# A change to a kernel

A Trainium2 kernel in raw Bass. Each change is traced through the code before it is run; then its result is given, and at the end why.

## The inputs

From the reference program:

~~~python
D_MODEL = 2048
BATCH = 1
SEQ = 256
DEPTH = 2
N_MEM = 256
MEM_HEADS = 4
MEM_HEAD_DIM = 128
MEM_WIDTH = MEM_HEADS * MEM_HEAD_DIM
MIX_WIDTH = D_MODEL
TOKEN_WIDTH = MIX_WIDTH - MEM_WIDTH
POOL_GROUPS = 4
POOL_WINDOWS = (2, 4, 8, 16)
POOL_GROUP_DIM = TOKEN_WIDTH // POOL_GROUPS
MLA_HEADS = 12
QK_NOPE_DIM = 128
QK_ROPE_DIM = 64
V_HEAD_DIM = 128
Q_LORA_RANK = 512
KV_LORA_RANK = 512
ROPE_THETA = 10000.0
Q_BLOCK = 128
MLA_SCALE = (QK_NOPE_DIM + QK_ROPE_DIM) ** -0.5
MLA_IN_WIDTH = Q_LORA_RANK + KV_LORA_RANK + QK_ROPE_DIM + MEM_WIDTH
MLA_OUT_WIDTH = MLA_HEADS * V_HEAD_DIM + MEM_WIDTH
D_FF = 5632
CONV_WIDTH = 3
N_POOL_LAYERS = (DEPTH + 1) // 2
N_MLA_LAYERS = DEPTH // 2
ALPHA = (2 * DEPTH) ** 0.25
BETA = (8 * DEPTH) ** -0.25
LN_EPS = 1e-5
RMS_EPS = 1e-6
kernel_name = "hybrid_pool_mla_memory_encoder"
~~~

The reference program's inputs, by name, type and shape:

~~~text
x: float32 [1, 256, 2048]
mem: float32 [1, 256, 2048]
positions: int32 [1, 256]
pool_w_in: float32 [1, 2048, 2048]
pool_group_w: float32 [1, 4, 384, 384]
pool_scale: float32 [1, 1536]
pool_w_out: float32 [1, 2048, 2048]
mla_w_in: float32 [1, 2048, 1600]
mla_q_norm_g: float32 [1, 512]
mla_kv_norm_g: float32 [1, 512]
mla_w_uq: float32 [1, 512, 2304]
mla_w_uk: float32 [1, 512, 1536]
mla_w_uv: float32 [1, 512, 1536]
mla_w_out: float32 [1, 2048, 2048]
mem_w_kv: float32 [2, 2048, 1024]
ln1_g: float32 [2, 2048]
ln1_b: float32 [2, 2048]
ln2_g: float32 [2, 2048]
ln2_b: float32 [2, 2048]
ffn_w_up: float32 [2, 2048, 11264]
ffn_conv_w: float32 [2, 3, 11264]
ffn_conv_b: float32 [2, 11264]
ffn_w_down: float32 [2, 5632, 2048]
~~~

## The kernel

This version passes the check below. Parts that the changes do not touch are left out, as marked.

~~~python
from contextlib import ExitStack
import concourse.bass as bass
from concourse import mybir
P = 128
F32 = mybir.dt.float32
F32R = mybir.dt.float32r
I32 = mybir.dt.int32
ALU = mybir.AluOpType
ACT = mybir.ActivationFunctionType
AX_X = mybir.AxisListType.X
RING = 4
UNIT = 1024
BANK = 512
HEAD = 128
ROPE = 64
WINDOWS = (2, 4, 8, 16)
PAD = 8
MAGIC = 1.5 * 2.0 ** 23
TWO_PI_PARTS = (6.28125, 1.9350051879882812e-03, 3.0199159819e-07)
class Steps:
    def __init__(self, engine, sem):
        self.engine, self.sem, self.n, self.turn = engine, sem, 0, 0
    def done(self, instruction):
        instruction.then_inc(self.sem, 1)
        self.n += 1
        return self.n
    def wait(self, n=None):
        self.engine.wait_ge(self.sem, (self.n if n is None else n) + self.turn)
    def loop(self, i, per_turn):
        self.first, self.per_turn = self.n, per_turn
        self.turn = i * per_turn
    def end_loop(self, turns):
        assert self.n - self.first == self.per_turn, (self.n - self.first, self.per_turn)
        self.turn = 0
        self.n = self.first + self.per_turn * turns
def encoder_trunk(nc, x, mem, positions, pool_w_in, pool_group_w, pool_scale, pool_w_out, mla_w_in,
                  mla_q_norm_g, mla_kv_norm_g, mla_w_uq, mla_w_uk, mla_w_uv, mla_w_out, mem_w_kv,
                  ln1_g, ln1_b, ln2_g, ln2_b, ffn_w_up, ffn_conv_w, ffn_conv_b, ffn_w_down, inv_freq, out):
    _, S, D = x.shape
    DEPTH = ffn_w_up.shape[0]
    FF = ffn_w_down.shape[1]
    KC = D // P
    FC = FF // P
    TB = S // P
    MEM_HEADS = mem_w_kv.shape[2] // (2 * HEAD)
    MLA_HEADS = mla_w_uk.shape[2] // HEAD
    QL = mla_w_uq.shape[1]
    LC = QL // P
    POOL_CH = D - MEM_HEADS * HEAD
    POOL_CHUNKS = POOL_CH // P
    GC = POOL_CHUNKS // len(WINDOWS)
    ALPHA = (2 * DEPTH) ** 0.25
    MEM_SCALE = HEAD ** -0.5
    MLA_SCALE = (HEAD + ROPE) ** -0.5
    assert (S, D, DEPTH, FC, MEM_HEADS, MLA_HEADS, LC) == (256, 2048, 2, 44, 4, 12, 4)
    UG = KC // 2
    DG = FC // 2
    FG = FC // 4
    U_IN0 = 2 * UG
    U_K = [0, U_IN0 + 4 * UG]
    U_GW = U_K[1] + UG
    U_OUT = [U_GW + 6, 0]
    U_V = [UG, U_OUT[0] + 4 * UG]
    U_UP = [U_V[1] + UG, 0]
    U_DOWN = [U_UP[0] + 2 * FG * UG, 0]
    U_IN1 = U_DOWN[0] + 4 * DG
    U_UQ = U_IN1 + 3 * UG + 2
    U_QR = U_UQ + 6
    U_UK = U_QR + 3
    U_UV = U_UK + 6
# ... lines 71 to 73 left out
    U_END = U_DOWN[1] + 4 * DG
    G_IN0, G_GW, G_OUT0 = 2, 7, 10
    G_K, G_V = [0, 6], [1, G_OUT0 + 4]
# ... lines 77 to 79 left out
    G_UQ = G_IN1 + 4
    G_QR = G_UQ + 3
    G_UK = G_QR + 2
    G_UV = G_UK + 3
    G_OUT1 = G_UV + 3
    G_OUT = [G_OUT0, G_OUT1]
    G_UP = [G_UP0, G_OUT1 + 4]
    G_DOWN = [G_DOWN0, G_OUT1 + 4 + 2 * FG]
    H_K, H_IN0 = [0, 5], 1
    H_GW = H_K[1] + 1
    H_OUT = [H_GW + 3, 0]
    H_UP = [H_OUT[0] + 3, 0]
    H_DOWN = [H_UP[0] + 2 * FG, 0]
    H_IN1 = H_DOWN[0] + 3
    H_UQ = H_IN1 + 4
    H_QR = H_UQ + 3
    H_UK = H_QR + 2
# ... lines 97 to 99 left out
    kv_scratch = nc.dram_tensor("kv_scratch", (P, 8 * S), F32, kind="Internal").ap()
    with ExitStack() as ctx:
        def sb(name, shape, dt=F32):
            return ctx.enter_context(nc.sbuf_tensor(name, shape, dt))
        def sem(name):
            return ctx.enter_context(nc.semaphore(name))
# ... lines 106 to 108 left out
        res = sb("res", [P, KC, S])
        KB = 1024
# ... lines 111 to 114 left out
        XY = base0
        AR = XY + KC * 2 * S * 4
        TR = AR + FC * 2 * S * 4
        assert nc.sbuf_base == TR + 3088 * 4, (nc.sbuf_base, TR)
        def at(name, shape, offset, dt=F32):
            return nc.alloc_sbuf_tensor_at(name, shape, dt, offset=offset)
        xy = at("xy", [P, KC, 2 * S], XY, F32R)
        act_hl = at("act_hl", [P, FC, 2 * S], AR, F32R)
        first_half = [at(f"first_half{k}", [P, 4, S], o) for k, o in ((0, AR + 32 * KB), (1, XY), (2, AR), (3, XY))]
# ... lines 124 to 137 left out
        u_pad = at("u_pad", [P, POOL_CHUNKS, S + 2 * PAD], AR + 32 * KB)
        win = [at(f"win{k}", [P, GC, S + 2 * PAD], TR + KB + 3264 * k) for k in range(2)]
        y_pool = [at(f"y_pool{k}", [P, 4, S], AR + (32 + 4 * k) * KB) for k in range(2)]
        pooled = at("pooled", [P, POOL_CHUNKS, 2 * S], AR + 65 * KB, F32R)
        qn_hl = at("qn_hl", [P, LC, 2 * S], AR, F32R)
        kvn_hl = at("kvn_hl", [P, LC, 2 * S], AR + 8 * KB, F32R)
        latent = at("latent", [P, LC, S], AR + 16 * KB)
        latent_sq = at("latent_sq", [P, LC, S], AR + 20 * KB)
        k_rope = at("k_rope", [P, 1, S], AR + 24 * KB)
        k_swap = at("k_swap", [P, 1, S], AR + 25 * KB)
        q_rope = at("q_rope", [P, MLA_HEADS // 2, S], AR + 26 * KB)
        q_swap = at("q_swap", [P, MLA_HEADS // 2, S], AR + 32 * KB)
        q_nope = at("q_nope", [P, MLA_HEADS, S], AR + 38 * KB)
        k_nope = at("k_nope", [P, MLA_HEADS, S], AR + 50 * KB)
        v_mla = at("v_mla", [P, TB, MLA_HEADS * HEAD], AR + 62 * KB)
        kv_back = at("kv_back", [P, 2, 4 * S], AR + 78 * KB)
        out_rows = at("out_rows", [P, TB, D], AR)
        h_pad = at("h_pad", [P, 4, S + 2], TR)
        gate = at("gate", [P, 4, S], TR + 4128)
        val = at("val", [P, 4, S], TR + 4128 + 4 * KB)
        probs = [at(f"probs{k}", [P, TB, S], TR + KB + 2 * KB * k) for k in range(3)]
        probs_t = [at(f"probs_t{k}", [P, TB, S], TR + 7 * KB + 2 * KB * k) for k in range(2)]
        soft = at("soft", [P, 4, 2 * 16], TR + 11 * KB)
        shift, mean, var, std, rstd, mean_rstd, fold_a = [at(n, [P, S], TR + KB * k) for k, n in enumerate(
            ["shift", "mean", "var", "std", "rstd", "mean_rstd", "fold_a"])]
        fold_b = at("fold_b", [P, 2, S], TR + 7 * KB)
        conv_col = sb("conv_col", [P, DEPTH, 4, 2 * FC])
        ln_col = sb("ln_col", [P, 4, DEPTH, KC])
        misc_col = sb("misc_col", [P, POOL_CHUNKS + 2 * LC])
        ident = sb("ident", [P, P])
        ones = sb("ones", [P, P])
        cos_t = sb("cos_t", [P, 1, S])
        sin_t = sb("sin_t", [P, 1, S])
        sign = sb("sign", [P, 1])
        freq = sb("freq", [P, 1])
        eps = sb("eps", [P, 1])
        inv_count = sb("inv_count", [P, len(WINDOWS), S])
        sqrt_warm = sb("sqrt_warm", [P, 1])
        silu_warm = sb("silu_warm", [P, 1])
        ps = ctx.enter_context(nc.psum_tensor("ps", [P, 8, BANK], F32))
        raw_landed = [sem(f"raw_landed{s}") for s in range(RING)]
        hi_ready = sem("hi_ready")
        lo_ready = sem("lo_ready")
# ... lines 181 to 192 left out
        x_hi = sem("x_hi")
        x_ready = sem("x_ready")
# ... lines 195 to 223 left out
        var_ready = sem("var_ready")
        std_ready = sem("std_ready")
        normed = sem("normed")
        affine = sem("affine")
# ... lines 228 to 251 left out
        def bank_set(g):
            return (g % 2) * 4
        def first_cols(g, nb=4):
            return ps[:, bank_set(g):bank_set(g) + nb, 0:S]
        def second_cols(g, nb=4):
            return ps[:, bank_set(g):bank_set(g) + nb, S:2 * S]
        def stat_banks(k):
            b = bank_set(LN_AT[k][4]) + 2
            return b, b + 1
        def head_bank(l, kind, n):
            n = {"scores": n % 3, "turned": 3 + n % 3, "out": 6 + n % 2}[kind]
            return (n + 4 * (1 - l)) % 8
        def wide(t, n):
            return t.to_broadcast([P, n, S])
        LN_AT = [(0, 0, U_OUT[0], UG, G_OUT[0], H_OUT[0]), (0, 1, U_DOWN[0], DG, G_DOWN[0], H_DOWN[0]),
                 (1, 0, U_OUT[1], UG, G_OUT[1], H_OUT[1]), (1, 1, U_DOWN[1], DG, G_DOWN[1], H_DOWN[1])]
        OUT_TURN = POOL_CHUNKS // 2
        PIECES = [(c, 1) for c in range(4)] + [(c, 2) for c in range(4, KC, 2)]
        NP = len(PIECES)
        U_NEXT = [U_V[1], U_IN1, U_UP[1], U_END]
        def pieces_in(j):
            return sum(c <= 2 * j + 1 for c, _ in PIECES)
        def splits_after(k, p):
            if k == 0:
                return min(U_NEXT[0] + RING + 2 + p, U_UP[0] + RING + 2)
            return U_NEXT[k] + min(PIECES[p][0] // 2, RING + 2 if k != 1 else KC)
        HEADS = [[("mem", h) for h in range(MEM_HEADS)],
                 [("mem", h) for h in range(MEM_HEADS)] + [("mla", h) for h in range(MLA_HEADS)]]
        HEAD0 = [0, MEM_HEADS]
        def y_chunk(l, n):
            kind, h = HEADS[l][n]
            return POOL_CHUNKS + h if kind == "mem" else h
        def n_loads(u):
            if U_QR <= u < U_QR + 3:
                return LC
            return 2 if U_GW <= u < U_GW + 6 or U_IN1 + 2 * UG <= u < U_IN1 + 2 * UG + 2 or U_UQ <= u < U_QR else 1
        def landed(u):
            return 16 * sum(n_loads(v) for v in range(u % RING, u + 1, RING))
        @block.sync
        def _(sp):
            def load(u, src, turn=0):
                s = u % RING
                if u >= RING:
                    sp.wait_ge(lo_ready, u - RING + 1 + turn)
                sp.dma_start(raw[:, s, :].rearrange("p (a b) -> p a b", a=2), src).then_inc(raw_landed[s], 16)
            def load_parts(u, parts):
                s = u % RING
                assert len(parts) == n_loads(u)
                sp.wait_ge(lo_ready, u - RING + 1)
                for cols, n, src in parts:
                    if cols is None:
                        dst = raw[:, s, :].rearrange("p (c w) -> p c w", c=8)[:, :, n * ROPE:(n + 1) * ROPE]
                    else:
                        dst = raw[:, s, cols].rearrange("p (a b) -> p a b", a=n)
                    sp.dma_start(dst, src).then_inc(raw_landed[s], 16)
            def rows(w):
                return w.rearrange("(c p) n -> p c n", p=P)
            def load_groups(u0, w, cols, n_units, first=0):
                for g, c in enumerate(cols):
                    for j in range(n_units):
                        r = 2 * ((j + first) % n_units)
                        load(u0 + g * n_units + j, rows(w)[:, r:r + 2, c:c + 512])
            def load_group_loop(u0, w, n_groups, n_units):
                with sp.Fori(0, n_groups // 2) as i:
                    for g in range(2):
                        for j in range(n_units):
                            load(u0 + g * n_units + j,
                                 rows(w)[:, 2 * j:2 * j + 2,
                                         bass.ds(i * 1024 + g * 512, 512)],
                                 i * (2 * n_units))
# ... lines 322 to 353 left out
            def load_ffn(l):
                with sp.Fori(0, FG) as i:
                    for h in range(2):
                        for j in range(UG):
                            load(U_UP[l] + h * UG + j,
                                 rows(ffn_w_up[l])[:, 2 * j:2 * j + 2, bass.ds(i * 512 + h * FF, 512)], i * (2 * UG))
                load_group_loop(U_DOWN[l], ffn_w_down[l], 4, DG)
# ... lines 361 to 405 left out
            def skip(n):
                state[0] = n
            return to, skip
        @block.scalar
        def _(act):
            step = Steps(act, act_step)
            def split(u, turn, turn16):
                s = u % RING
                act.wait_ge(raw_landed[s], landed(u) + turn16)
                if u >= RING:
                    act.wait_ge(units_done, u - RING + 1 + turn)
                act.activation(w_hi[:, s, :], raw[:, s, :], ACT.Copy).then_inc(hi_ready, 1)
            split_to, skip_to = walk(act, split)
            def half_out(e, g, dst, nb=4):
                split_to(e + RING)
                act.wait_ge(units_done, e)
                act.activation(dst, first_cols(g, nb), ACT.Copy).then_inc(halves, 1)
            for j in range(KC // 2):
                act.wait_ge(mem_turned, j + 1)
                act.activation(mem_hl[:, 2 * j:2 * j + 2, 0:S], ps[:, j, :].rearrange("p (a b) -> p a b", a=2),
                               ACT.Copy).then_inc(mem_hi, 1)
            split_to(RING)
            act.wait_ge(trig, 1)
# ... lines 429 to 431 left out
            def memory_keys(l):
                half_out(U_K[l] + UG, G_K[l], kv_mem[l][:, 0, :].rearrange("p (a b) -> p a b", a=4))
            memory_keys(0)
            split_to(U_IN0 + RING)
            for j in range(KC // 2):
                act.wait_ge(x_turned, j + 1)
                bank = ps[:, j % 4, :].rearrange("p (a b) -> p a b", a=2)
                act.activation(res[:, 2 * j:2 * j + 2, :], bank, ACT.Copy)
                act.activation(xy[:, 2 * j:2 * j + 2, 0:S], bank, ACT.Copy).then_inc(x_hi, 1)
            def attention(l):
                heads, h0 = HEADS[l], HEAD0[l]
                n = len(heads)
                for s in range(n + 3):
                    if s < n:
# ... lines 446 to 449 left out
                        for t in range(TB):
                            ins = act.activation(probs[s % 3][:, t, :], ps[:, head_bank(l, "scores", s), t * S:(t + 1) * S], ACT.Exp,
                                                 bias=soft[:, 1, 2 * s + t:2 * s + t + 1], scale=scale,
                                                 accum_out=soft[:, 2, 2 * s + t:2 * s + t + 1])
                        ins.then_inc(exps, 1)
                    if 2 <= s < n + 2:
                        h = s - 2
                        act.wait_ge(probs_turned, h0 + h + 1)
                        if h >= 2:
                            act.wait_ge(heads_out, h0 + h - 1)
                        act.activation(probs_t[h % 2][:].rearrange("p a b -> p (a b)"),
                                       ps[:, head_bank(l, "turned", h), :], ACT.Copy).then_inc(probs_t_ready, 1)
                    if s >= 3:
                        h = s - 3
                        act.wait_ge(heads_out, h0 + h + 1)
                        act.activation(xy[:, y_chunk(l, h), 0:S], ps[:, head_bank(l, "out", h), 0:S],
                                       ACT.Copy).then_inc(y_hi, 1)
            def layer_norm(k):
                l, which, u0, n_units, g0, _ = LN_AT[k]
                for g in range(3):
                    if g:
                        act.wait_ge(evacuated, g0 + g)
                    half_out(u0 + (g + 1) * n_units, g0 + g, first_half[k][:])
                    if g == 1:
                        act.wait_ge(stat_done, 3 * k + 1)
                        act.activation(shift[:], ps[:, stat_banks(k)[0], 0:S], ACT.Copy, scale=1.0 / 512) \
                            .then_inc(shift_ready, 1)
                        for gg, dst in ((0, sum_dd[k]), (1, squares[k])):
                            act.wait_ge(shifted, 4 * k + gg + 1)
                            act.activation(dst[:], res[:, 4 * gg:4 * gg + 4, :], ACT.Square).then_inc(squared, 1)
                    if g == 2:
                        act.wait_ge(sq_used, 2 * k + 1)
                        act.wait_ge(evacuated, g0 + 3)
                        act.activation(squares[k][:], res[:, 8:12, :], ACT.Square).then_inc(squared, 1)
                step.wait()
                step.done(act.activation(sqrt_warm[:], eps[:], ACT.Sqrt))
                split_to(u0 + 4 * n_units + RING - 1)
                act.wait_ge(sq_used, 2 * k + 2)
                for h in range(2):
                    act.wait_ge(shifted, 4 * k + 3 + h)
                    act.activation(squares[k][:, 2 * h:2 * h + 2, :], res[:, 12 + 2 * h:14 + 2 * h, :],
                                   ACT.Square).then_inc(squared, 1)
                split_to(u0 + 4 * n_units + RING + (k == 0))
                act.wait_ge(var_ready, k + 1)
                act.activation(std[:], var[:], ACT.Sqrt, bias=eps[:, 0:1]).then_inc(std_ready, 1)
                if k == 0:
                    split_to(U_NEXT[0] + RING + 2)
                for p, (c0, n) in enumerate(PIECES):
                    act.wait_ge(normed, NP * k + p + 1)
                    for c in range(c0, c0 + n):
                        ins = act.activation(res[:, c, :], res[:, c, :], ACT.Identity,
                                             scale=ln_col[:, 2 * which, l, c:c + 1],
                                             bias=ln_col[:, 2 * which + 1, l, c:c + 1])
                        if k < 3:
                            step.done(ins)
                    if k < 3:
                        step.wait()
                        act.activation(xy[:, c0:c0 + n, 0:S], res[:, c0:c0 + n, :], ACT.Copy).then_inc(x_hi, 1)
                        split_to(splits_after(k, p))
                    else:
                        ins.then_inc(affine, 1)
            def ffn(l):
                u0 = U_UP[l]
                A = RING + 2
                split_to(u0 + A)
                act.wait_ge(pad_zero, l + 1)
                act.activation(silu_warm[:], eps[:], ACT.Silu)
                with act.Fori(0, FG) as i:
                    def ahead(a, b):
                        for j in range(a, b):
                            split(u0 + j, i * (2 * UG), i * (2 * UG // RING * 16))
                    ahead(A, UG + RING)
                    act.wait_ge(units_done, i * (2 * UG) + (u0 + UG))
                    act.activation(h_pad[:, :, 1:S + 1], first_cols(G_UP[l]), ACT.Copy).then_inc(halves, 1)
                    ahead(UG + RING, UG + A + 4)
                    act.wait_ge(conv_gate, i + (FG * l + 1))
                    act.activation(gate[:], gate[:], ACT.Silu).then_inc(silu_done, 1)
                    ahead(UG + A + 4, 2 * UG + RING)
                    act.wait_ge(units_done, i * (2 * UG) + (u0 + 2 * UG))
                    act.activation(h_pad[:, :, 1:S + 1], first_cols(G_UP[l] + 1), ACT.Copy).then_inc(halves, 1)
                    ahead(2 * UG + RING, 2 * UG + A)
                    act.wait_ge(product, i + (FG * l + 1))
                    act.wait_ge(kv_saved, 16)
                    act.activation(act_hl[:, bass.ds(i * 4, 4), 0:S], val[:], ACT.Copy).then_inc(act_hi, 1)
                skip_to(u0 + A + 2 * FG * UG)
            half_out(U_IN0 + UG, G_IN0, q_mem[0][:])
# ... lines 536 to 538 left out
            for k in range(len(WINDOWS)):
# ... lines 540 to 543 left out
                act.activation(pooled[:, GC * k:GC * k + GC, 0:S], u_pad[:, GC * k:GC * k + GC, PAD:PAD + S],
                               ACT.Copy).then_inc(pool_hi, 1)
            attention(0)
            for g in range(3):
# ... lines 548 to 555 left out
                act.wait_ge(evacuated, G_GW + g + 1)
                act.activation(xy[:, 4 * g:4 * g + 4, 0:S], y_pool[g % 2][:], ACT.Copy).then_inc(pool_y_hi, 1)
            layer_norm(0)
            act.wait_ge(evacuated, G_V[1] + 1)
# ... lines 560 to 562 left out
            def latent_norm(n, e, g, gains):
# ... lines 564 to 569 left out
                act.wait_ge(lat_var, n + 1)
                act.activation(std[:], var[:], ACT.Sqrt).then_inc(lat_std, 1)
                split_to(e + RING + 2)
                act.wait_ge(lat_normed, n + 1)
# ... lines 574 to 576 left out
                step.wait()
                act.activation((qn_hl, kvn_hl)[n][:, :, 0:S], latent[:], ACT.Copy).then_inc(lat_hi, 1)
            def swap_halves(g, src, dst, quarters=range(4)):
                act.wait_ge(evacuated, g + 1)
                for q in quarters:
                    r, w = 32 * (q ^ 1), 32 * q
                    ins = act.activation(dst[w:w + 32, :, :], src[r:r + 32, :, :], ACT.Copy)
                ins.then_inc(swapped, 1)
# ... lines 585 to 603 left out
            for j in range(KC // 2):
                act.wait_ge(final_turned, j + 1)
                act.activation(out_rows[:, :, 2 * j * P:(2 * j + 2) * P],
                               ps[:, j, :].rearrange("p (t b) -> p t b", t=2), ACT.Copy).then_inc(out_copied, 1)
        @block.vector
        def _(dve):
            step = Steps(dve, dve_step)
            def split(u, turn, turn16):
                s = u % RING
                dve.wait_ge(hi_ready, u + 1 + turn)
                dve.tensor_tensor(w_lo[:, s, :], raw[:, s, :], w_hi[:, s, :], ALU.subtract).then_inc(lo_ready, 1)
            split_to, skip_to = walk(dve, split)
            def add_half(e, g, h, dst, nb=4):
                split_to(e + RING)
                dve.wait_ge(halves, h + 1)
                dve.tensor_tensor(dst, dst, second_cols(g, nb), ALU.add).then_inc(evacuated, 1)
            def rows_out(e, g, dst):
                split_to(e + RING)
                dve.wait_ge(units_done, e)
                b = bank_set(g)
                dve.tensor_copy(dst, ps[:, b:b + TB, :]).then_inc(evacuated, 1)
            for j in range(KC // 2):
                dve.wait_ge(mem_hi, j + 1)
                dve.tensor_tensor(mem_hl[:, 2 * j:2 * j + 2, S:2 * S], ps[:, j, :].rearrange("p (a b) -> p a b", a=2),
                                  mem_hl[:, 2 * j:2 * j + 2, 0:S], ALU.subtract).then_inc(mem_ready, 1)
            split_to(RING)
            dve.wait_ge(pos_landed, 32)
# ... lines 631 to 648 left out
            step.wait()
            dve.tensor_scalar(angle[:], angle[:], sign[:, 0:1], None, ALU.mult).then_inc(trig, 1)
            dve.tensor_scalar(turns[:], turns[:], -1.0, 1.5707964, ALU.mult, ALU.add).then_inc(trig, 1)
            def heads_of(t):
                return t.rearrange("p (a b) -> p a b", a=4)
            def memory_keys(l):
                add_half(U_K[l] + UG, G_K[l], H_K[l], heads_of(kv_mem[l][:, 0, :]))
            def memory_values(l):
                rows_out(U_V[l] + UG, G_V[l], kv_mem[l][:, 1, :].rearrange("p (a b) -> p a b", a=TB))
            memory_keys(0)
            memory_values(0)
            def x_lo(c, n, src):
                dve.tensor_tensor(xy[:, c:c + n, S:2 * S], src, xy[:, c:c + n, 0:S], ALU.subtract).then_inc(x_ready, 1)
            for j in range(KC // 2):
                dve.wait_ge(x_hi, j + 1)
                x_lo(2 * j, 2, ps[:, j % 4, :].rearrange("p (a b) -> p a b", a=2))
            for l in range(DEPTH):
# ... lines 666 to 668 left out
            dve.wait_ge(params_turned, 3)
            dve.tensor_copy(ln_col[:].rearrange("p a b c -> p (a b c)"), ps[:, 2, 0:P]).then_inc(params_ready, 1)
            dve.tensor_copy(misc_col[:], ps[:, 2, P:P + POOL_CHUNKS + 2 * LC]).then_inc(params_ready, 1)
            def attention(l):
                heads, h0 = HEADS[l], HEAD0[l]
                n = len(heads)
                for s in range(n + 3):
                    if s < n:
# ... lines 677 to 681 left out
                        step.wait()
                        dve.tensor_scalar(soft[:, 1, c], soft[:, 0, c], -scale, None, ALU.mult).then_inc(neg_max, 1)
                    if 1 <= s <= n:
                        c = slice(2 * (s - 1), 2 * (s - 1) + TB)
# ... lines 686 to 699 left out
            def layer_norm(k):
                l, which, u0, n_units, g0, h0 = LN_AT[k]
                def chunks(g):
                    return res[:, 4 * g:4 * g + 4, :]
                alpha = dict(scalar=ALPHA, op0=ALU.mult)
                shift4 = wide(shift[:].unsqueeze(1), 4)
                for g in range(3):
# ... lines 707 to 713 left out
                    step.wait()
                    dve.tensor_tensor(chunks(g), chunks(g), first_half[k][:], ALU.add).then_inc(evacuated, 1)
                    dve.wait_ge(evacuated, g0 + g + 1)
                    if g == 0:
                        step.done(dve.tensor_tensor(fold_b[:], res[:, 0:2, :], res[:, 2:4, :], ALU.add))
                        step.wait()
                        dve.tensor_tensor(fold_a[:], fold_b[:, 0, :], fold_b[:, 1, :], ALU.add).then_inc(col_sum, 1)
                    if g == 1:
                        dve.wait_ge(shift_ready, k + 1)
                        for gg in range(2):
                            dve.tensor_tensor(chunks(gg), chunks(gg), shift4, ALU.subtract).then_inc(shifted, 1)
                        for gg in (2, 3):
                            step.done(dve.scalar_tensor_tensor(out=chunks(gg), in0=chunks(gg), in1=shift4,
# ... lines 727 to 733 left out
                step.wait()
                dve.tensor_tensor(fold_a[:], fold_b[:, 0, :], fold_b[:, 1, :], ALU.add).then_inc(sums_ready, 1)
                dve.wait_ge(sums_ready, 2 * k + 1)
                dve.wait_ge(sq_used, 2 * k + 2)
                step.done(dve.tensor_tensor(fold_b[:], sum_dd[k][:, 0:2, :], sum_dd[k][:, 2:4, :], ALU.add))
                step.wait()
                dve.tensor_tensor(sum_dd[k][:, 0, :], fold_b[:, 0, :], fold_b[:, 1, :], ALU.add) \
                    .then_inc(sums_ready, 1)
                e = u0 + 4 * n_units
                split_to(e + RING - 1)
                dve.wait_ge(units_done, e)
                b3 = bank_set(g0 + 3)
                for h in range(2):
                    two = res[:, 12 + 2 * h:14 + 2 * h, :]
                    dve.tensor_tensor(two, two, ps[:, b3 + 2 * h:b3 + 2 * h + 2, 0:S], ALU.add).then_inc(shifted, 1)
                for h in range(2):
                    dve.wait_ge(shifted, 4 * k + 3 + h)
                    dve.tensor_tensor(sum_d[k][:, h, :], res[:, 12 + 2 * h, :], res[:, 13 + 2 * h, :],
                                      ALU.add).then_inc(tail_sum, 1)
                for h in range(2):
                    dve.wait_ge(squared, 5 * k + 4 + h)
                    dve.tensor_tensor(squares[k][:, 2 * h, :], squares[k][:, 2 * h, :], squares[k][:, 2 * h + 1, :],
                                      ALU.add).then_inc(tail_sum, 1)
                dve.sem_inc(evacuated, 1)
                b_d, b_dd = stat_banks(k)
                split_to(e + RING + (k == 0))
                dve.wait_ge(stat_done, 3 * k + 2)
                step.done(dve.tensor_scalar(mean[:], ps[:, b_d, 0:S], 1.0 / D, None, ALU.mult))
                step.wait()
                step.done(dve.tensor_tensor(mean_rstd[:], mean[:], mean[:], ALU.mult))
                step.wait()
                dve.wait_ge(stat_done, 3 * k + 3)
                dve.scalar_tensor_tensor(out=var[:], in0=ps[:, b_dd, 0:S], scalar=1.0 / D,
                                         in1=mean_rstd[:], op0=ALU.mult, op1=ALU.subtract).then_inc(var_ready, 1)
                dve.wait_ge(std_ready, k + 1)
                step.done(dve.reciprocal(rstd[:], std[:]))
                step.wait()
                step.done(dve.tensor_tensor(mean_rstd[:], mean[:], rstd[:], ALU.mult))
                if k == 0:
                    split_to(U_NEXT[0] + RING + 2)
                for p in range(NP + 1):
                    if p < NP:
                        c0, n = PIECES[p]
                        piece = res[:, c0:c0 + n, :]
                        step.done(dve.tensor_tensor(piece, piece, wide(rstd[:].unsqueeze(1), n), ALU.mult))
                        step.wait()
                        dve.tensor_tensor(piece, piece, wide(mean_rstd[:].unsqueeze(1), n), ALU.subtract) \
                            .then_inc(normed, 1)
                    if p >= 1 and k < 3:
                        c0, n = PIECES[p - 1]
                        dve.wait_ge(x_hi, KC // 2 + NP * k + p)
                        x_lo(c0, n, res[:, c0:c0 + n, :])
                        split_to(splits_after(k, p - 1))
            def ffn(l):
                u0 = U_UP[l]
                A = RING + 2
                split_to(u0 + A)
                dve.memset(h_pad[:, :, 0:1], 0.0)
                dve.memset(h_pad[:, :, S + 1:S + 2], 0.0).then_inc(pad_zero, 1)
                def convolve(dst, chunk, between=lambda: None):
                    def col(t, b):
                        return conv_col[:, l, t, bass.ds(chunk + b, 1)]
                    done = [step.done(dve.tensor_scalar(dst[:, b, :], h_pad[:, b, 1:S + 1], col(1, b), col(3, b),
                                                        ALU.mult, ALU.add)) for b in range(4)]
                    for t in (0, 2):
                        between()
                        for b in range(4):
                            step.wait(done[b])
                            done[b] = step.done(dve.scalar_tensor_tensor(
                                out=dst[:, b, :], in0=h_pad[:, b, t:t + S], scalar=col(t, b), in1=dst[:, b, :],
                                op0=ALU.mult, op1=ALU.add))
                with dve.Fori(0, FG) as i:
                    step.loop(i, 24)
                    at_ = [A]
                    def ahead(n):
                        for j in range(at_[0], n):
                            split(u0 + j, i * (2 * UG), 0)
                        at_[0] = n
                    def hidden(half):
                        g = G_UP[l] + half
                        dve.wait_ge(halves, i * 2 + (H_UP[l] + half + 1))
                        dve.tensor_tensor(h_pad[:, :, 1:S + 1], h_pad[:, :, 1:S + 1], second_cols(g), ALU.add) \
                            .then_inc(evacuated, 1)
                        dve.wait_ge(evacuated, i * 2 + (g + 1))
                    ahead(UG + RING)
                    hidden(0)
                    convolve(gate, i * 4, lambda: ahead(at_[0] + 1))
                    step.wait()
                    dve.sem_inc(conv_gate, 1)
                    ahead(2 * UG + RING)
                    hidden(1)
                    convolve(val, i * 4 + FC, lambda: ahead(at_[0] + 1))
                    assert at_[0] == 2 * UG + A
                    dve.wait_ge(silu_done, i + (FG * l + 1))
                    step.wait()
                    dve.tensor_tensor(val[:], val[:], gate[:], ALU.mult).then_inc(product, 1)
                    dve.wait_ge(act_hi, i + (FG * l + 1))
                    a = act_hl[:, bass.ds(i * 4, 4), :]
                    dve.tensor_tensor(a[:, :, S:2 * S], val[:], a[:, :, 0:S], ALU.subtract).then_inc(act_ready, 1)
                step.end_loop(FG)
                skip_to(u0 + A + 2 * FG * UG)
# ... lines 835 to 837 left out
            for k in range(len(WINDOWS)):
# ... lines 839 to 842 left out
                dve.wait_ge(windowed, k + 1)
                dve.tensor_tensor(u, win[(k + 1) % 2][:, :, PAD:PAD + S], u, ALU.subtract).then_inc(pool_diff, 1)
                dve.wait_ge(pool_hi, k + 1)
                p = pooled[:, GC * k:GC * k + GC, :]
                dve.tensor_tensor(p[:, :, S:2 * S], u, p[:, :, 0:S], ALU.subtract).then_inc(pooled_ready, 1)
            attention(0)
            for g in range(3):
# ... lines 850 to 858 left out
                y = xy[:, 4 * g:4 * g + 4, :]
                dve.tensor_tensor(y[:, :, S:2 * S], yp[:], y[:, :, 0:S], ALU.subtract).then_inc(pool_y_ready, 1)
            layer_norm(0)
            memory_values(1)
            ffn(0)
            layer_norm(1)
            def latent_norm(n, e, g, h):
# ... lines 866 to 869 left out
                step.wait()
                dve.tensor_tensor(sq[:, 0, :], sq[:, 0, :], sq[:, 1, :], ALU.add).then_inc(lat_sum, 1)
                split_to(e + RING + 1)
                dve.wait_ge(lat_stat, n + 1)
# ... lines 874 to 882 left out
                hl = (qn_hl, kvn_hl)[n]
                dve.tensor_tensor(hl[:, :, S:2 * S], latent[:], hl[:, :, 0:S], ALU.subtract).then_inc(latent_ready, 1)
            def rotate(n, t, swap, width):
                dve.wait_ge(swapped, (1, 3)[n - 1])
                step.done(dve.tensor_tensor(t[:], t[:], cos_t[:].to_broadcast([P, width, S]), ALU.mult))
                step.done(dve.tensor_tensor(swap[:], swap[:], sin_t[:].to_broadcast([P, width, S]), ALU.mult))
                step.wait()
                dve.tensor_tensor(t[:], t[:], swap[:], ALU.add).then_inc(rope_ready, 1)
            latent_norm(0, U_IN1 + UG, G_IN1, H_IN1)
            latent_norm(1, U_IN1 + 2 * UG, G_IN1 + 1, H_IN1 + 1)
# ... lines 893 to 912 left out
        def _(pool):
# ... lines 914 to 921 left out
            for k, w in enumerate(WINDOWS):
# ... lines 923 to 926 left out
                for t in range(S - h + 1, S):
                    pool.memset(inv_count[:, k, t:t + 1], 1.0 / (S - t + h))
            pool.wait_ge(mem_turned, KC // 2)
            pool.memset(u_pad[:, :, 0:PAD], 0.0)
            pool.memset(u_pad[:, :, PAD + S:], 0.0).then_inc(pads_ready, 1)
            pool.wait_ge(pads_ready, 1)
            for k, w in enumerate(WINDOWS):
# ... lines 934 to 948 left out
                pool.tensor_tensor(win[(k + 1) % 2][:, :, PAD:PAD + S], src[:, :, PAD:PAD + S],
                                   wide(inv_count[:, k:k + 1, :], GC), ALU.mult).then_inc(windowed, 1)
            for k in range(4):
                for g in range(1, 3):
                    pool.wait_ge(squared, 5 * k + g + 1)
                    if g > 1:
                        pool.wait_ge(sq_used, 2 * k + g - 1)
                    pool.tensor_tensor(sum_dd[k][:], sum_dd[k][:], squares[k][:], ALU.add).then_inc(sq_used, 1)
        @block.tensor
        def _(pe):
# ... lines 959 to 992 left out
            def banks_free(g, turn=0):
                pe.wait_ge(evacuated, g - 1 + turn)
            def xy_chunk(j):
                return lambda c: xy[:, 2 * j + c, :]
            def column_sums(bank, src):
                return pe.matmul(ps[:, bank, 0:S], ones[:], src, start=True, stop=True)
# ... lines 999 to 1006 left out
            def memory_group(u, g, kind):
                for j in range(UG):
                    pe.wait_ge(mem_ready, j + 1)
                    (multiply, multiply_rows)[kind](u + j, g, lambda c: mem_hl[:, 2 * j + c, :], 2,
                                                    first=j == 0, last=j == UG - 1)
# ... lines 1012 to 1016 left out
            for j in range(KC // 2):
                if j >= 4:
                    pe.wait_ge(x_ready, j - 3)
                for c in range(2):
                    for t in range(TB):
# ... lines 1022 to 1025 left out
            for l in range(DEPTH):
                pe.wait_ge(x_ready, 5 + l)
                for t in range(4):
                    ins = pe.transpose(ps[:, l, t * 2 * FC:(t + 1) * 2 * FC], conv_rows[:, l, t, :],
                                       ident[0:2 * FC, 0:2 * FC])
                ins.then_inc(params_turned, 1)
            pe.wait_ge(x_ready, 7)
            n_misc = POOL_CHUNKS + 2 * LC
            pe.transpose(ps[:, 2, 0:P], ln_rows[:], ident[:])
# ... lines 1035 to 1080 left out
            def early_sums(k):
                b_d, b_dd = stat_banks(k)
                pe.wait_ge(sums_ready, 2 * k + 2)
                pe.matmul(ps[:, b_d, 0:S], ones[:], fold_a[:], start=True, stop=False)
                pe.matmul(ps[:, b_dd, 0:S], ones[:], sum_dd[k][:, 0, :], start=True, stop=False)
            def last_sums(k):
                for i, (bank, rows_) in enumerate(zip(stat_banks(k), ((sum_d[k], (0, 1)), (squares[k], (0, 2))))):
                    for h in range(2):
                        pe.wait_ge(tail_sum, 4 * k + 2 * i + h + 1)
                        ins = pe.matmul(ps[:, bank, 0:S], ones[:], rows_[0][:, rows_[1][h], :], start=False, stop=h == 1)
                    ins.then_inc(stat_done, 1)
            def mix_out(l):
                k = 2 * l
                n_heads = HEAD0[l] + len(HEADS[l])
                for g in range(4):
# ... lines 1096 to 1101 left out
                    for j in range(UG):
# ... lines 1103 to 1110 left out
                        if g == 1 and j == 4:
                            pe.wait_ge(col_sum, k + 1)
                            column_sums(stat_banks(k)[0], fold_a[:]).then_inc(stat_done, 1)
                        if g == 2 and j == 0:
                            pe.wait_ge(shift_ready, k + 1)
# ... lines 1116 to 1129 left out
            def ffn(l):
                k = 2 * l + 1
                with pe.Fori(0, FG) as i:
                    for h in range(2):
                        g = G_UP[l] + h
                        banks_free(g, i * 2)
                        if h == 0:
                            pe.wait_ge(var_ready, 2 * l + 1)
                        for j in range(UG):
                            if h == 0:
                                pe.wait_ge(x_ready, KC // 2 + NP * 2 * l + pieces_in(j))
                            multiply(U_UP[l] + h * UG + j, g, xy_chunk(j), 2, first=j == 0, last=j == UG - 1,
                                     turn=i * (2 * UG))
                flat = act_hl[:].rearrange("p a b -> p (a b)")
                loops = (DG - 6) // RING
                for g in range(4):
                    gg, u = G_DOWN[l] + g, U_DOWN[l] + g * DG
                    banks_free(gg)
                    if g == 2:
                        pe.wait_ge(shift_ready, k + 1)
                    for j in range(2):
                        pe.wait_ge(act_ready, FG * l + 1)
                        multiply(u + j, gg, lambda c: act_hl[:, 2 * j + c, :], 2, first=j == 0, narrow=g == 3)
                    pe.wait_ge(act_ready, FG * l + FG - 2)
                    with pe.Fori(0, loops) as i:
                        for j in range(RING):
                            multiply(u + 2 + j, gg,
                                     lambda c: flat[:, bass.ds(i * (2 * RING * 2 * S) + (4 + 2 * j + c) * 2 * S, 2 * S)],
                                     2, turn=i * RING, narrow=g == 3)
                    if g == 1:
                        pe.wait_ge(col_sum, k + 1)
                        column_sums(stat_banks(k)[0], fold_a[:]).then_inc(stat_done, 1)
                    if g == 3:
                        early_sums(k)
                    pe.wait_ge(act_ready, FG * l + FG)
                    for j in range(DG - RING, DG):
                        multiply(u + j, gg, lambda c: act_hl[:, 2 * j + c, :], 2, last=j == DG - 1,
                                 narrow=g == 3)
                last_sums(k)
            pe.wait_ge(params_ready, 4)
            for g in range(4):
                banks_free(G_IN0 + g)
                for j in range(UG):
                    if g == 0:
                        pe.wait_ge(x_ready, j + 1)
                        if j == 0:
                            pe.wait_ge(x_ready, 8)
                    multiply(U_IN0 + g * UG + j, G_IN0 + g, xy_chunk(j), 2, first=j == 0, last=j == UG - 1)
            banks_free(G_K[1])
# ... lines 1179 to 1207 left out
            g = G_IN1
            pe.wait_ge(var_ready, 2)
            for n in range(2):
                banks_free(g + n)
                for j in range(UG):
                    if n == 1 and j == 2:
                        pe.wait_ge(lat_sum, 1)
                        column_sums(bank_set(g), latent_sq[:, 0, :]).then_inc(lat_stat, 1)
                    pe.wait_ge(x_ready, KC // 2 + NP + pieces_in(j))
                    multiply(U_IN1 + n * UG + j, g + n, xy_chunk(j), 2, first=j == 0, last=j == UG - 1)
            pe.wait_ge(lat_var, 1)
# ... lines 1219 to 1233 left out
            for r in range(3):
# ... lines 1235 to 1239 left out
                for b in range(2):
                    for c in range(LC):
# ... lines 1242 to 1244 left out
                        if c == LC - 1:
                            pe.matmul(bank[:, S:2 * S], lo, xc[:, 0:S], start=False, stop=False)
                            ins = pe.matmul(bank, hi, xc, start=False, stop=True)
                        else:
                            pe.matmul(bank, hi, xc, start=c == 0, stop=False)
                            pe.matmul(bank[:, S:2 * S], lo, xc[:, 0:S], start=False, stop=False)
                ins.then_inc(units_done, 1)
            pe.wait_ge(latent_ready, 2)
            for n in range(3):
                banks_free(G_UK + n)
                for j in range(2):
                    multiply(U_UK + 2 * n + j, G_UK + n, lambda c: kvn_hl[:, 2 * j + c, :], 2, first=j == 0, last=j == 1)
            for n in range(3):
                banks_free(G_UV + n)
                for j in range(2):
                    multiply_rows(U_UV + 2 * n + j, G_UV + n, lambda c: kvn_hl[:, 2 * j + c, :], 2,
                                  first=j == 0, last=j == 1)
            pe.wait_ge(evacuated, G_UV + 2)
            pe.wait_ge(kv_loaded, 16)
            attention(1)
            mix_out(1)
            ffn(1)
            pe.wait_ge(var_ready, 4)
            pe.wait_ge(evacuated, G_DOWN[1] + 4)
            for j in range(KC // 2):
                pe.wait_ge(affine, pieces_in(j))
                for t in range(TB):
                    for c in range(2):
                        ins = pe.transpose(ps[:, j, t * 2 * P + c * P:t * 2 * P + (c + 1) * P],
                                           res[:, 2 * j + c, t * P:(t + 1) * P], ident[:])
                ins.then_inc(final_turned, 1)
LN_EPS = 1e-5
RMS_EPS = 1e-6
_INS = ["x", "mem", "positions", "pool_w_in", "pool_group_w", "pool_scale", "pool_w_out", "mla_w_in", "mla_q_norm_g",
        "mla_kv_norm_g", "mla_w_uq", "mla_w_uk", "mla_w_uv", "mla_w_out", "mem_w_kv", "ln1_g", "ln1_b", "ln2_g",
        "ln2_b", "ffn_w_up", "ffn_conv_w", "ffn_conv_b", "ffn_w_down"]
def kernel(**inputs):
    import numpy as _np
    import concourse.bacc as _bacc
    from concourse import mybir as _mybir
    from concourse.bass_utils import run_bass_kernel_spmd as _run
    nc = _bacc.Bacc("TRN2", target_bir_lowering=False, num_devices=1)
    arrays, args = {}, []
    for name in _INS:
        a = _np.ascontiguousarray(inputs[name])
        arrays[f"in_{name}_dram"] = a
        args.append(nc.dram_tensor(f"in_{name}_dram", a.shape, _mybir.dt.from_np(a.dtype), kind="ExternalInput").ap())
    half = ROPE // 2
    freqs = _np.float32(10000.0) ** (-_np.arange(0, ROPE, 2, dtype=_np.float32) / _np.float32(ROPE))
    arrays["rotary_freq"] = _np.ascontiguousarray(_np.tile(freqs, P // half).reshape(P, 1).astype(_np.float32))
    args.append(nc.dram_tensor("rotary_freq", (P, 1), _mybir.dt.float32, kind="ExternalInput").ap())
    shape = inputs["x"].shape
    args.append(nc.dram_tensor("out_0_dram", shape, _mybir.dt.float32, kind="ExternalOutput").ap())
# ... lines 1298 to 1301 left out
~~~

## The check

Each version is built for the chip and then run in the instruction-level simulator with its race detector on. The run must end, and the outputs must be finite and agree with the reference within bounds. A version can fail by a data race, a semaphore race, a deadlock, NaN or inf, wrong values, a read of memory that it has not written, or a refusal by the build. The simulator fills memory that was never written with NaN and refuses most reads of bytes that still belong to an earlier tile. The race detector takes semaphore waits and drains, with what follows from them, as order. Queue order serves between TensorE's matmuls and transposes, except in the row-tile case below; on another engine it does not order a compute instruction's write after an earlier compute instruction's read, whatever the distance. It also counts as data races, when nothing orders them, two engines on one PSUM bank and 32-partition quadrant, reads included; two matmuls from different row tiles of one tiling mode into one bank and quadrant; and two Pool instructions in which different Q7 cores both read or both write the same 16 partitions, the cores being counted from each operand's start partition. A wait on an engine's compute instruction covers its earlier compute instructions. Most reads of SBUF or PSUM bytes last written under another tensor's name are refused, padding included.

## Change 1, to the kernel above

~~~diff
--- before.py
+++ after.py
@@ -158,8 +158,8 @@
         probs = [at(f"probs{k}", [P, TB, S], TR + KB + 2 * KB * k) for k in range(3)]
         probs_t = [at(f"probs_t{k}", [P, TB, S], TR + 7 * KB + 2 * KB * k) for k in range(2)]
         soft = at("soft", [P, 4, 2 * 16], TR + 11 * KB)
-        shift, mean, var, std, rstd, mean_rstd, fold_a = [at(n, [P, S], TR + KB * k) for k, n in enumerate(
-            ["shift", "mean", "var", "std", "rstd", "mean_rstd", "fold_a"])]
+        shift, mean, var, std, rstd, mean_sq, fold_a = [at(n, [P, S], TR + KB * k) for k, n in enumerate(
+            ["shift", "mean", "var", "std", "rstd", "mean_sq", "fold_a"])]
         fold_b = at("fold_b", [P, 2, S], TR + 7 * KB)
         conv_col = sb("conv_col", [P, DEPTH, 4, 2 * FC])
         ln_col = sb("ln_col", [P, 4, DEPTH, KC])
@@ -268,13 +268,15 @@
         OUT_TURN = POOL_CHUNKS // 2
         PIECES = [(c, 1) for c in range(4)] + [(c, 2) for c in range(4, KC, 2)]
         NP = len(PIECES)
+        EARLY = 3
         U_NEXT = [U_V[1], U_IN1, U_UP[1], U_END]
         def pieces_in(j):
             return sum(c <= 2 * j + 1 for c, _ in PIECES)
         def splits_after(k, p):
             if k == 0:
                 return min(U_NEXT[0] + RING + 2 + p, U_UP[0] + RING + 2)
-            return U_NEXT[k] + min(PIECES[p][0] // 2, RING + 2 if k != 1 else KC)
+            first_left = RING if p > 1 else RING - 1
+            return U_NEXT[k] + max(first_left, min(PIECES[p][0] // 2, RING + 2 if k != 1 else KC))
         HEADS = [[("mem", h) for h in range(MEM_HEADS)],
                  [("mem", h) for h in range(MEM_HEADS)] + [("mla", h) for h in range(MLA_HEADS)]]
         HEAD0 = [0, MEM_HEADS]
@@ -469,11 +471,13 @@
                 for g in range(3):
                     if g:
                         act.wait_ge(evacuated, g0 + g)
-                    half_out(u0 + (g + 1) * n_units, g0 + g, first_half[k][:])
                     if g == 1:
+                        split_to(u0 + 2 * n_units + 1)
                         act.wait_ge(stat_done, 3 * k + 1)
                         act.activation(shift[:], ps[:, stat_banks(k)[0], 0:S], ACT.Copy, scale=1.0 / 512) \
                             .then_inc(shift_ready, 1)
+                    half_out(u0 + (g + 1) * n_units, g0 + g, first_half[k][:])
+                    if g == 1:
                         for gg, dst in ((0, sum_dd[k]), (1, squares[k])):
                             act.wait_ge(shifted, 4 * k + gg + 1)
                             act.activation(dst[:], res[:, 4 * gg:4 * gg + 4, :], ACT.Square).then_inc(squared, 1)
@@ -489,25 +493,33 @@
                     act.wait_ge(shifted, 4 * k + 3 + h)
                     act.activation(squares[k][:, 2 * h:2 * h + 2, :], res[:, 12 + 2 * h:14 + 2 * h, :],
                                    ACT.Square).then_inc(squared, 1)
-                split_to(u0 + 4 * n_units + RING + (k == 0))
+                if k == 0:
+                    split_to(U_NEXT[0] + RING + 1)
                 act.wait_ge(var_ready, k + 1)
                 act.activation(std[:], var[:], ACT.Sqrt, bias=eps[:, 0:1]).then_inc(std_ready, 1)
                 if k == 0:
                     split_to(U_NEXT[0] + RING + 2)
+                bias = ln_col[:, 2 * which + 1, l, :]
+                def add_bias(p):
+                    c0, n = PIECES[p]
+                    if k < 3:
+                        act.wait_ge(x_ready, KC // 2 + NP * k + p + 1)
+                    for c in range(c0, c0 + n):
+                        ins = act.activation(res[:, c, :], res[:, c, :], ACT.Identity, bias=bias[:, c:c + 1])
+                    ins.then_inc(affine, 1)
                 for p, (c0, n) in enumerate(PIECES):
                     act.wait_ge(normed, NP * k + p + 1)
+                    if k == 3:
+                        add_bias(p)
+                        continue
                     for c in range(c0, c0 + n):
-                        ins = act.activation(res[:, c, :], res[:, c, :], ACT.Identity,
-                                             scale=ln_col[:, 2 * which, l, c:c + 1],
-                                             bias=ln_col[:, 2 * which + 1, l, c:c + 1])
-                        if k < 3:
-                            step.done(ins)
-                    if k < 3:
-                        step.wait()
-                        act.activation(xy[:, c0:c0 + n, 0:S], res[:, c0:c0 + n, :], ACT.Copy).then_inc(x_hi, 1)
-                        split_to(splits_after(k, p))
-                    else:
-                        ins.then_inc(affine, 1)
+                        ins = act.activation(xy[:, c, 0:S], res[:, c, :], ACT.Identity, bias=bias[:, c:c + 1])
+                    ins.then_inc(x_hi, 1)
+                    if p:
+                        add_bias(p - 1)
+                    split_to(splits_after(k, p))
+                if k < 3:
+                    add_bias(NP - 1)
             def ffn(l):
                 u0 = U_UP[l]
                 A = RING + 2
@@ -756,33 +768,45 @@
                                       ALU.add).then_inc(tail_sum, 1)
                 dve.sem_inc(evacuated, 1)
                 b_d, b_dd = stat_banks(k)
-                split_to(e + RING + (k == 0))
+                if k == 0:
+                    split_to(e + RING + 1)
                 dve.wait_ge(stat_done, 3 * k + 2)
                 step.done(dve.tensor_scalar(mean[:], ps[:, b_d, 0:S], 1.0 / D, None, ALU.mult))
                 step.wait()
-                step.done(dve.tensor_tensor(mean_rstd[:], mean[:], mean[:], ALU.mult))
+                step.done(dve.tensor_tensor(mean_sq[:], mean[:], mean[:], ALU.mult))
                 step.wait()
                 dve.wait_ge(stat_done, 3 * k + 3)
                 dve.scalar_tensor_tensor(out=var[:], in0=ps[:, b_dd, 0:S], scalar=1.0 / D,
-                                         in1=mean_rstd[:], op0=ALU.mult, op1=ALU.subtract).then_inc(var_ready, 1)
+                                         in1=mean_sq[:], op0=ALU.mult, op1=ALU.subtract).then_inc(var_ready, 1)
+                gain, bias = ln_col[:, 2 * which, l, :], ln_col[:, 2 * which + 1, l, :]
+                def centre(p):
+                    c0, n = PIECES[p]
+                    piece = res[:, c0:c0 + n, :]
+                    step.done(dve.tensor_tensor(piece, piece, wide(mean[:].unsqueeze(1), n), ALU.subtract))
+                for p in range(EARLY):
+                    centre(p)
                 dve.wait_ge(std_ready, k + 1)
                 step.done(dve.reciprocal(rstd[:], std[:]))
-                step.wait()
-                step.done(dve.tensor_tensor(mean_rstd[:], mean[:], rstd[:], ALU.mult))
                 if k == 0:
                     split_to(U_NEXT[0] + RING + 2)
                 for p in range(NP + 1):
                     if p < NP:
                         c0, n = PIECES[p]
-                        piece = res[:, c0:c0 + n, :]
-                        step.done(dve.tensor_tensor(piece, piece, wide(rstd[:].unsqueeze(1), n), ALU.mult))
+                        if p >= EARLY:
+                            centre(p)
                         step.wait()
-                        dve.tensor_tensor(piece, piece, wide(mean_rstd[:].unsqueeze(1), n), ALU.subtract) \
-                            .then_inc(normed, 1)
+                        for c in range(c0, c0 + n):
+                            ins = dve.scalar_tensor_tensor(out=res[:, c, :], in0=res[:, c, :], scalar=gain[:, c:c + 1],
+                                                           in1=rstd[:], op0=ALU.mult, op1=ALU.mult)
+                        ins.then_inc(normed, 1)
                     if p >= 1 and k < 3:
                         c0, n = PIECES[p - 1]
                         dve.wait_ge(x_hi, KC // 2 + NP * k + p)
-                        x_lo(c0, n, res[:, c0:c0 + n, :])
+                        for c in range(c0, c0 + n):
+                            ins = dve.scalar_tensor_tensor(out=xy[:, c, S:2 * S], in0=res[:, c, :],
+                                                           scalar=bias[:, c:c + 1], in1=xy[:, c, 0:S],
+                                                           op0=ALU.add, op1=ALU.subtract)
+                        ins.then_inc(x_ready, 1)
                         split_to(splits_after(k, p - 1))
             def ffn(l):
                 u0 = U_UP[l]
@@ -1267,7 +1291,7 @@
             pe.wait_ge(var_ready, 4)
             pe.wait_ge(evacuated, G_DOWN[1] + 4)
             for j in range(KC // 2):
-                pe.wait_ge(affine, pieces_in(j))
+                pe.wait_ge(affine, NP * 3 + pieces_in(j))
                 for t in range(TB):
                     for c in range(2):
                         ins = pe.transpose(ps[:, j, t * 2 * P + c * P:t * 2 * P + (c + 1) * P],
~~~

### Trace

1. The diff, in order.
   - `mean_rstd` becomes `mean_sq`, at the same bytes TR+5 KB.
   - `EARLY = 3` is added, and `splits_after` gets a floor of 3 or 4 for k>0.
   - ACT: for g==1 the `shift` copy moves ahead of `half_out`. The split before `std` stays only for k==0. The pieces now write xy hi as res+bias, and `add_bias` updates res later, incrementing `affine` in every layer.
   - DVE: the split is likewise limited to k==0. `centre` subtracts `mean`, three pieces of it before `std_ready`. A fused gain*rstd replaces two ops, and lo becomes (res+bias)-hi.
   - PE: the final wait becomes `affine` ≥ NP*3+pieces_in(j).

2. The name `mean_sq`. It is written by `step.done(dve.tensor_tensor(mean_sq[:], mean[:], mean[:], ALU.mult))`, waited for, then read by the `var` instruction under the same name. No printed line uses `mean_rstd` any more. Parts of `latent_norm` are left out; the printed parts use var and std only.

3. The moved shift. Can ACT wait for `stat_done` 3k+1 while PE needs a split not yet made?
   - mix_out has n_units 8. PE's column sum sits at g==1, j==4, unit u0+12. ACT first runs `split_to(u0 + 2 * n_units + 1)`, read as units through u0+16. Unit u0+16 needs `units_done` u0+13, so unit u0+12 finished. `col_sum` comes from DVE's g==0 trip, fed by ACT's g==0 `half_out`, already issued. DVE then proceeds to lo splits through u0+16 without needing the shift.
   - FFN down has n_units 22 and loops=(22-6)//4=4, so the column sum follows unit 17 of group 1. ACT splits through u0+44, which needs unit u0+40 done (j=18). PE reaches it after `col_sum`, which again needs only g==0.
   - DVE may stand at `hi_ready` for u0+17 (or u0+45) until ACT's later `half_out`; `col_sum` has already been issued by then. No cycle.

4. Bytes and bank of the early shift. The bank is bank_set(g0)+2. `act.wait_ge(evacuated, g0 + g)` still stands above it, and PE writes group 1 in the other four banks. Group 2 reuses the bank only after `pe.wait_ge(shift_ready, k + 1)`. For k odd the shift bytes lie in h_pad; DVE's `col_sum` follows all its convolution reads, and `stat_done` follows `col_sum`. The early write is ordered.

5. Early centring. Does DVE overwrite res chunks 0 to 2 while ACT still squares them? The square of chunks 0:4 precedes later `squared` increments, and DVE has run `dve.wait_ge(squared, 5 * k + 4 + h)`, covering those ACT reads. DVE's own earlier reads of res precede `tail_sum`; PE waits for that, and DVE waits for `stat_done` 3k+3. `mean` was waited for through `step.wait()`. Pieces 3 to 9 come after `std_ready`.

6. Was a needed wait lost after `reciprocal`? Its `step.wait()` and the product are gone. At p=0 no `centre` runs, and the `step.wait()` before the fused instruction covers the reciprocal and the three centres. At p=3, `centre(3)` is followed by the same wait; at p=9, chunks 14 and 15 likewise. The RAW cases are covered. That matters, as the Trainium skill's VectorE page says the drain does not make a same-engine read-after-write safe.

7. `ln_col` is now read by DVE, which also wrote it. Is there an order? The copy increments `params_ready`; PE runs `pe.wait_ge(params_ready, 4)` (2 conv, 1 ln, 1 misc) before any U_IN0 unit. DVE waits for `units_done` at `e` in layer_norm(0), well past those units. The order follows through PE.

8. The handshake by hand, k=1, with x_hi and x_ready at 8+10 beforehand.
   - p=0: DVE gives normed 11; ACT writes hi 0, x_hi 19. DVE gives normed 12, waits x_hi 19, writes lo 0, x_ready 19.
   - p=1: ACT writes hi 1, then `add_bias(0)` waits x_ready 8+10+1=19. DVE reaches lo 0 without needing add_bias.
   - p=5: `add_bias(4)` waits 23, the lo of piece 4, which needs x_hi 23 from ACT's previous trip.
   - End: lo 9 needs hi 9; the trailing `add_bias(9)` waits 28. No cycle.
   In `add_bias` ACT writes res after its own read for hi and after DVE's read for lo. `x_ready` follows DVE's wait on that `x_hi`, so both reads are finished. For two-chunk pieces the increment on the last instruction covers the first.

9. Splits with the new floor. PIECES starts are 0,1,2,3,4,6,...,14, so for k=1 the values are 3,3,4,4,4,4,4,5,6,7.
   - The earlier `split_to(u0+4*n_units+RING-1)` has reached e+3. Unit e+3 is split after p=2 and needs unit e-1 done, true since PE finished its group.
   - p=7 splits e+4, needing unit e, hence pieces 0 and 1. p=9 splits e+6, needing unit e+2, hence five pieces, whose lo DVE has issued.
   - k=2 ends at 6, which matches `split_to(u0 + A)` in ffn. For k=0 the target e+RING+1 equals U_NEXT[0]+RING+1, since e=U_V[1]. k=3 has no units beyond U_END; how walk bounds them is left out, and the target is only lowered.

10. Lifetime of mean and rstd. ffn's memset of h_pad columns touches TR+1032 (mean) and TR+4124 (rstd). DVE's last mean read is a step waited for at p=9. Its last rstd read carries normed, and DVE later waits the x_hi ACT gave after that normed. The memset is ordered after both.

11. res into the next layer. Is the trailing bias seen? `add_bias(9)` precedes ACT's later splits, and DVE's split waits `hi_ready` for those before the next residual update. Lines of DVE's next layer_norm are left out, but these printed waits suffice. `affine` gets 10 per layer, thus 30 before k=3; the final wait is 30+pieces_in(j), j=0 giving 32 and j=7 giving 40. Single engine, one increment each.

12. Operands and values. The new fused ops have SBUF inputs all starting at partition 0, [P,1] fp32 scalars, and float32r xy used as before. `activation` with Identity and a bias column computes res+bias, since ScalarE gives func(scale*in+bias). (res-mean)*gain*rstd+bias equals the old expression up to rounding; lo uses the same sum minus hi.

13. Weighing. The riskiest access is ACT's in-place bias write to res, closed by `act.wait_ge(x_ready, KC // 2 + NP * k + p + 1)`; next is DVE's early centring, closed by the squared and stat_done waits. No fault is found, and what remains is the left-out text of walk, latent_norm and mix_out. The forecast is a pass.

Verdict before the run: it passes the check (chance of passing: 88 in 100).

### Result

The version passed the check.

## Why change 1 passed

A near version deadlocked:

~~~text
DeadlockException: Deadlock detected!
simulate(): machine quiescent with 46 timeline(s) still parked — deadlock:
  core 0 I-2042: parked on SemWait { wait: SyncWait { sync_type: semaphore, id: 152, ant_name: Some("var_ready"), wait_mode: sem_ge_imm, wait_value: Some(1), wait_reg: None }, receive_overhead_ns: 8 }
  core 0 I-346: parked on SemWait { wait: SyncWait { sync_type: semaphore, id: 105, ant_name: Some("lo_ready"), wait_mode: sem_ge_imm, wait_value: Some(98), wait_reg: None }, receive_overhead_ns: 0 }
[cut]
~~~

From that version to this one:

~~~diff
--- before.py
+++ after.py
@@ -495,5 +495,5 @@
                                    ACT.Square).then_inc(squared, 1)
                 if k == 0:
-                    split_to(U_NEXT[0] + 1)
+                    split_to(U_NEXT[0] + RING + 1)
                 act.wait_ge(var_ready, k + 1)
                 act.activation(std[:], var[:], ACT.Sqrt, bias=eps[:, 0:1]).then_inc(std_ready, 1)
~~~

The near version broke in the first layer norm (k=0), where two engines walk the same weight units in step. DVE runs `split_to(e + RING + 1)` before it writes `var`, and each of its splits waits for `hi_ready`. So ACT must have split as far before it blocks on `act.wait_ge(var_ready, k + 1)`. The line that holds is `split_to(U_NEXT[0] + RING + 1)`.

From the code, `U_OUT[0]` is 62 and `e` = `U_NEXT[0]` = `U_V[1]` = 94, so both targets are 99, meaning units through 98.

The near version asked ACT only for 95. ACT had already run `split_to(u0 + 4 * n_units + RING - 1)`, target 97, so the call added nothing. ACT then waited for `var_ready` 1, while DVE needed ACT's split of unit 97.

The message fits. One instruction is parked on `var_ready` ≥ 1 and another on `lo_ready` ≥ 98. The second is likely the load of unit 101 (101-4+1 = 98), with `lo_ready` stopped at 97. The message does not name engines, so those assignments are likely. The rule, from the code, is that an engine must not wait for a result whose producer first needs that engine's later work.

The trace in hindsight. The forecast was right. Step 9 held the deciding fact, "the target e+RING+1 equals U_NEXT[0]+RING+1", both 99. It passed quickly over why that equality matters: with a smaller ACT target, ACT and DVE block each other through `var_ready` and `hi_ready`. Step 13 ranked the bias write and early centring as riskiest instead. Recounted and correct: the step 9 floors 3,3,4,4,4,4,4,5,6,7, the step 8 waits 19, 23 and 28, and the step 11 totals 32 and 40. Steps 3, 7, 9 and 11 rest partly on left-out lines (mix_out, DVE's layer_norm, the conv copies, walk). The pass settles their ordering doubts for the simulator; no chip run is shown.

To carry over. When a change moves or narrows work that two engines walk in step, compare how far each has gone at every wait between them. The engine about to wait must already have issued everything the producer of that semaphore still needs from it.
